# A change to a kernel

A Trainium2 kernel in Tile. Each change is traced through the code before it is run; then its result is given, and at the end why.

## The inputs

From the reference program:

~~~python
D_MODEL = 1024
BATCH = 1
SEQ = 1024
DEPTH = 2
N_MIXERS = 2
N_GLA = (DEPTH + 1) // 2
N_DIFF = DEPTH // 2
GLA_HEADS = 4
GLA_DK = D_MODEL // 2
GLA_DV = D_MODEL
GLA_HK = GLA_DK // GLA_HEADS
GLA_HV = GLA_DV // GLA_HEADS
GLA_GATE_RANK = 16
GLA_TAU = 16.0
GLA_CHUNK = 64
DIFF_HEADS = 8
DIFF_HEAD_DIM = D_MODEL // (2 * DIFF_HEADS)
Q_BLOCK = 128
D_FF = -(-8 * D_MODEL // (3 * 256)) * 256
NORM_EPS = 1e-6
SUBLN_EPS = 1e-5
kernel_name = "hybrid_gla_diffattn_swiglu"
_drawn_inputs = setup_inputs
def setup_inputs(seed: int = 0) -> dict:
    key = jax.random.key(seed)
    ks = jax.random.split(key, 20)
    D = D_MODEL
    def w(k, shape, fan_in):
        return jax.random.normal(k, shape, jnp.float32) * fan_in ** -0.5
    def gain(k, shape):
        return 1.0 + 0.02 * jax.random.normal(k, shape, jnp.float32)
    gla_in_w = 2 * GLA_DK + 2 * GLA_DV
    return {
        "x": jax.random.normal(ks[0], (BATCH, SEQ, D), jnp.float32),
        "gla_w_in": w(ks[1], (N_GLA, D, gla_in_w), D),
        "gla_w_gate_a": w(ks[2], (N_GLA, D, GLA_GATE_RANK), D),
        "gla_w_gate_b": w(ks[3], (N_GLA, GLA_GATE_RANK, GLA_DK), GLA_GATE_RANK),
        "gla_b_gate": 0.1 * jax.random.normal(ks[4], (N_GLA, GLA_DK), jnp.float32),
        "gla_norm": gain(ks[5], (N_GLA, GLA_HV)),
        "gla_w_out": w(ks[6], (N_GLA, GLA_DV, D), GLA_DV),
        "diff_w_in": w(ks[7], (N_DIFF, D, 3 * D), D),
        "diff_lam_q1": 0.1 * jax.random.normal(ks[8], (N_DIFF, DIFF_HEAD_DIM), jnp.float32),
        "diff_lam_k1": 0.1 * jax.random.normal(ks[9], (N_DIFF, DIFF_HEAD_DIM), jnp.float32),
        "diff_lam_q2": 0.1 * jax.random.normal(ks[10], (N_DIFF, DIFF_HEAD_DIM), jnp.float32),
        "diff_lam_k2": 0.1 * jax.random.normal(ks[11], (N_DIFF, DIFF_HEAD_DIM), jnp.float32),
        "diff_norm": gain(ks[12], (N_DIFF, 2 * DIFF_HEAD_DIM)),
        "diff_w_out": w(ks[13], (N_DIFF, D, D), D),
        "norm_mixer": gain(ks[14], (DEPTH, D)),
        "norm_ffn": gain(ks[15], (DEPTH, D)),
        "ffn_w_in": w(ks[16], (DEPTH, D, 2 * D_FF), D),
        "ffn_w_out": w(ks[17], (DEPTH, D_FF, D), D_FF),
        "norm_final": gain(ks[18], (D,)),
    }
def setup_inputs(seed=0):
    import zlib
    import numpy as np
    out = dict(_drawn_inputs(seed))
    spreads = {}
    factors = {'gla_norm': 3.797,
     'diff_lam_k1': 8.0,
     'diff_lam_q2': 8.0,
     'diff_norm': 6.419,
     'norm_ffn': 2.761,
     'norm_final': 2.902}
    for name, (base, spread) in spreads.items():
        noise = np.random.default_rng([zlib.crc32(name.encode()), seed]).standard_normal(out[name].shape)
        drawn = base * np.exp(spread * noise) if base else spread * noise
        out[name] = __import__('jax').numpy.asarray(drawn.astype(out[name].dtype))
    for name, factor in factors.items():
        out[name] = (out[name] * factor).astype(out[name].dtype)
    return out
~~~

## The kernel

This version passes the check below. Parts that the changes do not touch are left out, as marked.

~~~python
import math
from contextlib import ExitStack
import concourse.bass as bass
import concourse.tile as tile
from concourse import mybir
from concourse._compat import with_exitstack
F32 = mybir.dt.float32
F32R = mybir.dt.float32r
BF16 = mybir.dt.bfloat16
U8 = mybir.dt.uint8
AF = mybir.ActivationFunctionType
ALU = mybir.AluOpType
AX = mybir.AxisListType
P = 128
S = 1024
D = 1024
KD = D // P
NH = 2
HT = S // NH
GH = 4
CPH = HT // P
# ... lines 22 to 33 left out
LEVELS = (64, 32, 16, 8, 4, 2, 1)
LAMBDA_INIT = 0.8 - 0.6 * math.exp(-0.3 * 1)
def merge(main, filler):
# ... lines 37 to 40 left out
    for i, f in enumerate(main):
        out.append(f)
# ... lines 43 to 48 left out
        self.tiles = tiles
# ... lines 50 to 56 left out
def trunk_kernel(ctx: ExitStack, tc: tile.TileContext, xT, gin, gv, ga, gb, gout,
                 din, dv, dout, fin, foutc, foutd, vecs, lamv, outT):
    nc = tc.nc
    mm = nc.tensor.matmul
    const = ctx.enter_context(tc.tile_pool(name="const", bufs=1))
    xpool = ctx.enter_context(tc.tile_pool(name="xpool", bufs=1))
    hpool = ctx.enter_context(tc.tile_pool(name="hpool", bufs=1))
    tmp = ctx.enter_context(tc.tile_pool(name="tmp", bufs=2))
    ident = const.tile([P, P], F32, name="ident")
    identb = const.tile([P, P], BF16, name="identb")
    ones = const.tile([P, P], F32, name="ones")
    cmask = const.tile([P, P], BF16, name="cmask")
    vec = const.tile([P, 48], F32, name="vec")
    neglam = const.tile([P, 1], F32, name="neglam")
    gdiff = const.tile([P, 1], F32, name="gdiff")
# ... lines 72 to 81 stand in the diff
    nc.vector.memset(eps5, 1e-5)
    nc.gpsimd.affine_select(out=ident, in_=ones, pattern=[[-1, P]], base=0, channel_multiplier=1,
                            compare_op=ALU.is_equal, fill=0.0)
    nc.vector.tensor_copy(out=identb, in_=ident)
    nc.vector.memset(cmask, 0.0)
    nc.gpsimd.affine_select(out=cmask, in_=cmask, pattern=[[-1, P]], base=0, channel_multiplier=1,
                            compare_op=ALU.is_ge, fill=-1e30)
    dots = const.tile([P, 2], F32, name="dots")
    def lam_consts():
        lamb = tmp.tile([P, HT], F32, name="sq", bufs=2)[:, :256].rearrange("p (a b) -> p a b", a=4)
        nc.scalar.dma_start(out=lamb, in_=lamv.partition_broadcast(P))
        pr = tmp.tile([P, HT], F32, name="sq", bufs=2)[:, :128].rearrange("p (a b) -> p a b", a=2)
        for i in range(2):
            nc.vector.tensor_tensor(out=pr[:, i, :], in0=lamb[:, 2 * i, :], in1=lamb[:, 2 * i + 1, :], op=ALU.mult)
        nc.vector.reduce_sum(out=dots, in_=pr, axis=AX.X)
        nc.scalar.activation(out=dots, in_=dots, func=AF.Exp)
        nc.vector.tensor_tensor(out=neglam, in0=dots[:, 1:2], in1=dots[:, 0:1], op=ALU.subtract)
        nc.vector.tensor_scalar(out=neglam, in0=neglam, scalar1=-LAMBDA_INIT, scalar2=None, op0=ALU.add)
        nc.vector.tensor_scalar(out=gdiff, in0=vec[:, 42:43], scalar1=1.0 - LAMBDA_INIT, scalar2=None,
                                op0=ALU.mult)
    wpool = ctx.enter_context(tc.tile_pool(name="wpool", bufs=1))
# ... lines 103 to 105 left out
        for name, bufs in pools:
            PS[name] = pc.enter_context(tc.tile_pool(name=name, bufs=bufs, space=bass.MemoryType.PSUM,
                                                     reuse_waits="tile"))
    def bank(name="A"):
        return PS[name].tile([P, HT], F32, name=f"ps{name}")
    turn = {"i": 3}
    def raw_w():
        return wpool.tile([P, 1024], F32, name="wraw", bufs=2)
    def w_set(i):
        return [wpool.tile([P, 1024], F32R, name=f"w{i}{c}") for c in "hl"]
    def load_w(src):
        raw = raw_w()
        hi, lo = w_set(turn["i"])
        turn["i"] = (turn["i"] + 1) % NW
        nc.sync.dma_start(out=raw, in_=src)
        nc.scalar.copy(out=hi, in_=raw)
        tmp_last["w"] = nc.vector.tensor_tensor(out=lo, in0=raw, in1=hi.bitcast(F32), op=ALU.subtract).ins
        return hi, lo
    def split(hi, lo, src):
        ins = nc.scalar.copy(out=hi, in_=src)
        nc.vector.tensor_tensor(out=lo, in0=src, in1=hi.bitcast(F32), op=ALU.subtract)
        return ins
    def mm3(ps, ahi, alo, bhi, blo, start, stop):
        mm(ps, ahi, bhi, start=start, stop=False)
        mm(ps, ahi, blo, start=False, stop=False)
        mm(ps, alo, bhi, start=False, stop=stop)
    tmp_last = {}
    def exp_ln_table():
        return tc.keep_in_program_order(nc.scalar.preload_act_table_set("natural_log_exp_and_others"))
    def scratch(name):
        return tmp.tile([P, HT], F32, name=name, bufs=2 if name == "sq" else 1)
    def rstd_of(sqsum, n, eps, pool, rs=None, t=None, c=slice(0, HT)):
# ... lines 138 to 150 stand in the diff
            nc.scalar.activation(out=sq[:, c], in_=xt[k][s][:, c], func=AF.Square)
            if acc:
                tmp_last["sq"] = nc.vector.tensor_tensor(out=acc[:, c], in0=acc[:, c], in1=sq[:, c], op=ALU.add).ins
            acc = acc or sq
        return acc
    def rms_stats(s, rs=None):
        return rstd_of(squares(s, range(KD)), D, 1e-6, "A", rs)
    hh = [[None] * NH for _ in range(KD)]
    hl = [[None] * NH for _ in range(KD)]
    def norm_h(gcol, s):
        rs = rms_stats(s)
        for k in range(KD):
            t = tmp.tile([P, HT], F32, name="sq", bufs=2)
            nc.vector.scalar_tensor_tensor(out=t, in0=xt[k][s], scalar=vec[:, gcol + k:gcol + k + 1],
                                           in1=rs, op0=ALU.mult, op1=ALU.mult)
            hh[k][s] = hpool.tile([P, HT], F32R, name=f"hh{k}_{s}")
            hl[k][s] = hpool.tile([P, HT], F32R, name=f"hl{k}_{s}")
            split(hh[k][s], hl[k][s], t)
    def h_of(s):
        return [hh[k][s] for k in range(KD)], [hl[k][s] for k in range(KD)]
    def proj_half(w, s, ps):
        hi, lo = w
        for k in range(KD):
            mm3(ps, hi[:, k * P:(k + 1) * P], lo[:, k * P:(k + 1) * P], hh[k][s], hl[k][s],
                k == 0, k == KD - 1)
    def proj_group(items, s, more):
        for k in range(KD):
            more[k]()
            for (hi, lo), ps in items:
                mm3(ps, hi[:, k * P:(k + 1) * P], lo[:, k * P:(k + 1) * P], hh[k][s], hl[k][s],
                    k == 0, k == KD - 1)
    def out_half(wts, acts, s, m, ps=None):
        ps = bank() if ps is None else ps
# ... lines 184 to 186 left out
        nc.vector.tensor_tensor(out=xt[m][s], in0=xt[m][s], in1=ps, op=ALU.add)
    def first_weights(layer, s):
        w = []
        for i in range(2):
            raw = raw_w()
            nc.sync.dma_start(out=raw, in_=fin[layer, i * DFT])
            blk = []
            for j in range(2):
                hi, lo = [hpool.tile([P, HT], F32R, name=f"h{c}{2 * i + j}_{s}") for c in "hl"]
                split(hi, lo, raw[:, j * HT:(j + 1) * HT])
                blk += [(hi[:, o:o + P], lo[:, o:o + P]) for o in range(0, HT, P)]
            w.append(blk)
        return {"g": w[0], "u": w[1]}
    pcA = ExitStack()
# ... lines 201 to 214 stand in the diff
        nc.scalar.dma_start(out=gbt, in_=gb)
        attn = [gp.tile([P, HT], F32, name=f"attn{i}") for i in range(2)]
        g1 = {}
        umat = gp.tile([P, P], F32, name="umat")
        masks = {}
        tl = {}
        def load_gate():
            hi, lo = load_w(ga)
            v = lambda t: t.rearrange("p (k c) -> p k c", c=P)[:, :, 16:32]
            nc.vector.tensor_copy(out=v(hi), in_=v(lo))
            return hi
        def gate1_steps(w, s, ps):
            def one(k):
                for h in (hh[k][s], hl[k][s]):
# ... lines 229 to 237 stand in the diff
            emit(gate1_steps(load_gate(), s, ps))
            gate1_out(s, ps)
        def build_masks():
            nc.gpsimd.memset(umat, 1.0 / 16.0)
            nc.gpsimd.affine_select(out=umat, in_=umat, pattern=[[1, P]], base=0, channel_multiplier=-1,
# ... lines 243 to 249 stand in the diff
                mk = gp.tile([P, n], U8, name=f"mask{m}")
                if m == 0:
                    nc.gpsimd.affine_select(out=mf, in_=mf, pattern=[[0, CPH], [-1, P]], base=0,
                                            channel_multiplier=1, compare_op=ALU.is_equal, fill=0.0)
                else:
                    nb = P // (2 * m)
                    nc.gpsimd.affine_select(out=mf, in_=mf, pattern=[[0, CPH], [-2 * m, nb], [0, m]], base=0,
                                            channel_multiplier=1, compare_op=ALU.is_ge, fill=0.0)
                    nc.gpsimd.affine_select(out=mf, in_=mf, pattern=[[0, CPH], [2 * m, nb], [0, m]],
                                            base=m - 1, channel_multiplier=-1, compare_op=ALU.is_ge, fill=0.0)
                nc.gpsimd.tensor_copy(out=mk, in_=mf)
# ... lines 261 to 270 stand in the diff
                norm_h(0, 1)
        def norm_early():
            with tc.issue_after(tl["done", NU - 2].ins):
                norm_h(16, 0)
        def qkv_steps(u):
            s, h = divmod(u, GH)
            steps = []
            def qk(which, idx):
                w = load_w(gin[idx])
                ps = bank()
                proj_half(w, s, ps)
                qk_out(which, u, ps)
            def vstep(t, c):
                if t == 0:
                    c["w"] = [load_w(gv[h, i]) for i in range(2)]
                if t % 2 == 0:
                    c["ps"] = bank()
                    tl["v", u, t // 2] = gp.tile([P, 2, 256], F32, name=f"v{t // 2}", bufs=2)
                ps = c["ps"][:, (t % 2) * 256:(t % 2 + 1) * 256]
                o = t * P
                for k in range(KD):
                    hi, lo = c["w"][k // 4]
                    j = (k % 4) * 256
# ... lines 294 to 300 stand in the diff
                steps.append(lambda: qk("k", 4 + h))
            for t in range(CPH):
                steps.append(lambda t=t: vstep(t, cv))
            if u == GH:
                steps = [norm_late, lambda: gate1(1)] + steps
            return steps
        def r_steps(u):
            s, h = divmod(u, GH)
            def rstep(vt):
                w = load_w(gin[8 + 2 * h + vt])
# ... lines 311 to 317 stand in the diff
            s, h = divmod(u, GH)
            c = {}
            steps = []
            at = attn[u % 2]
            def gate():
                zp = bank("B")
                for t in range(CPH):
                    mm(zp[:, t * P:(t + 1) * P], g1[s][:, t * P:(t + 1) * P], gbt[:, h * P:(h + 1) * P],
                       start=True, stop=True)
                e = work()
                nc.scalar.activation(out=e, in_=zp, func=AF.Abs)
                nc.scalar.activation(out=e, in_=e, func=AF.Exp, scale=-1.0)
                nc.scalar.activation(out=e, in_=e, func=AF.Ln, bias=1.0)
                gk = work()
                nc.vector.scalar_tensor_tensor(out=gk, in0=zp, scalar=0.0, in1=e, op0=ALU.min, op1=ALU.subtract)
                bp = bank("B")
                for t in range(CPH):
                    mm(bp[:, t * P:(t + 1) * P], gk[:, t * P:(t + 1) * P], umat, start=True, stop=True)
                tl["b", u] = gp.tile([P, HT], F32, name="b", bufs=2)
                nc.scalar.copy(out=tl["b", u], in_=bp)
            tl["gate", u] = gate
            def level(m):
                q, k, b = tl["q", u], tl["k", u], tl["b", u]
                v4 = lambda t: t.rearrange("p (n two m) -> p n two m", two=2, m=m)
                bv, qv, kv, av = v4(b), v4(q), v4(k), v4(at)
# ... lines 343 to 366 stand in the diff
                for t in range(CPH):
                    sl = slice(t * P, (t + 1) * P)
                    mm(ps[:, sl], k[:, sl], q[:, sl], start=True, stop=True)
                nc.vector.copy_predicated(out=at, mask=masks[0], data=ps)
            def kdec():
                k, b = tl["k", u], tl["b", u]
                c["n"] = CPH if s == 0 else CPH - 1
                kd = work()
                b3 = b.rearrange("p (c t) -> p c t", t=P)
                nc.vector.tensor_tensor(out=kd.rearrange("p (c t) -> p c t", t=P),
                                        in0=b3[:, :, P - 1:P].broadcast_to([P, CPH, P]), in1=b3, op=ALU.subtract)
                nc.scalar.activation(out=kd, in_=kd, func=AF.Exp)
                nc.vector.tensor_tensor(out=kd, in0=kd, in1=k, op=ALU.mult)
                tp = bank("B")
# ... lines 381 to 383 left out
                nc.scalar.copy(out=c["kdT"][:, :c["n"] * P], in_=tp[:, :c["n"] * P])
            def qdec():
                eb = work()
                nc.scalar.activation(out=eb, in_=tl["b", u], func=AF.Exp)
                c["last"] = gp.tile([P, CPH], F32, name="last", bufs=2)
                nc.vector.tensor_copy(out=c["last"], in_=eb.rearrange("p (c t) -> p c t", t=P)[:, :, P - 1])
                nc.vector.tensor_tensor(out=eb, in0=eb, in1=tl["q", u], op=ALU.mult)
                c["qe"] = eb
            def state():
                kdT, last = c["kdT"], c["last"]
                for t in range(c["n"]):
                    if t % 2 == 0:
                        kv = bank("B")
                    cc = s * CPH + t
                    kvp = kv[:, (t % 2) * 256:(t % 2 + 1) * 256]
                    mm(kvp, kdT[:, t * P:(t + 1) * P], tl["v", u, t // 2][:, t % 2, :], start=True, stop=True)
                    if t == CPH - 1:
                        st = gp.tile([P, 256], F32, name=f"sth{h}")
                    else:
                        st = gp.tile([P, 256], F32, name="st", bufs=3)
                    if cc == 0:
                        nc.vector.tensor_copy(out=st, in_=kvp)
                    else:
                        nc.vector.scalar_tensor_tensor(out=st, in0=tl["s", h, cc], scalar=last[:, t:t + 1],
                                                       in1=kvp, op0=ALU.mult, op1=ALU.add)
                    tl["s", h, cc + 1] = st
            def outp(vt):
                ps = bank("B")
                vs = slice(vt * P, (vt + 1) * P)
                for t in range(CPH):
                    cc = s * CPH + t
                    sl = slice(t * P, (t + 1) * P)
                    mm(ps[:, sl], tl["v", u, t // 2][:, t % 2, vs], at[:, sl], start=True, stop=cc == 0)
                    if cc > 0:
                        mm(ps[:, sl], tl["s", h, cc][:, vs], c["qe"][:, sl], start=False, stop=True)
                o = work()
                nc.scalar.copy(out=o, in_=ps)
                c["o", vt] = o
            def norm():
                for vt in range(2):
                    nc.scalar.activation(out=tl["r", u, vt], in_=tl["r", u, vt], func=AF.Silu)
                with tc.issue_after(exp_ln_table().ins):
                    norm2()
            def norm2():
                acc = tmp.tile([P, HT], F32, name="sqacc", bufs=1)
                sq = tmp.tile([P, HT], F32, name="sq", bufs=2)
                nc.scalar.activation(out=acc, in_=c["o", 0], func=AF.Square)
                nc.scalar.activation(out=sq, in_=c["o", 1], func=AF.Square)
                nc.vector.tensor_tensor(out=acc, in0=acc, in1=sq, op=ALU.add)
                rs = rstd_of(acc, 256, 1e-6, "B")
                for vt in range(2):
                    o = c["o", vt]
                    nc.vector.scalar_tensor_tensor(out=o, in0=o, scalar=vec[:, 40 + vt:41 + vt],
                                                   in1=tl["r", u, vt], op0=ALU.mult, op1=ALU.mult)
                    nc.vector.tensor_tensor(out=o, in0=o, in1=rs, op=ALU.mult)
                    oh = gp.tile([P, HT], F32R, name=f"oh{vt}", bufs=2)
                    ol = gp.tile([P, HT], F32R, name=f"ol{vt}", bufs=2)
                    tl["done", u] = split(oh, ol, o)
                    tl["on", u, vt] = (oh, ol)
            steps.append(lambda: level(64))
            steps.append(kdec)
            steps.append(lambda: level(32))
            steps.append(qdec)
            steps.append(lambda: level(16))
            steps.append(state)
            for m in (8, 4, 2, 1):
                steps.append(lambda m=m: level(m))
            steps.append(diag)
            for vt in range(2):
                steps.append(lambda vt=vt: outp(vt))
            steps.append(norm)
            return steps
        def out_steps(*us):
            s = us[0] // GH
            c = {}
            def one(m):
                if m == 0:
                    c["w"] = [load_w(gout[(2 * (u % GH) + i) * P:(2 * (u % GH) + i + 1) * P, :])
# ... lines 462 to 471 stand in the diff
        build_masks()
        lam_consts()
        emit(qkv_steps(0))
        NU = NH * GH
        units = [unit_steps(0)]
        tl["gate", 0]()
        for u in range(NU):
            fill = r_steps(u)
            if u == NU - 1:
                o = out_steps(u - 2, u - 1)
                fill += o[:3] + [norm_early] + o[3:]
            elif 0 < u < NU - 2:
                fill += out_steps(u - 1)
            if u + 1 < NU:
                fill += qkv_steps(u + 1)
            spare["s"] = {0: 1, 1: 1, 2: 1, 4: 0, 5: 0, 6: 0}.get(u)
            st = units[u]
            if u + 1 < NU:
                units.append(unit_steps(u + 1))
                if u + 1 == GH:
                    fill.append(tl["gate", u + 1])
                else:
                    st = st[:7] + [tl["gate", u + 1]] + st[7:]
            emit(merge(st, fill))
# ... lines 496 to 498 left out
    def swiglu(layer, gcol, first_w, last, first=0):
        a, b = first, 1 - first
        KH = KD // 2
        JS = range(KH)
        ND = 2
        tt = nc.vector.tensor_tensor
        with ExitStack() as pc:
            fp = pc.enter_context(tc.tile_pool(name=f"fp{layer}", bufs=1, reuse_waits="tile"))
            acts, W, st, B, c = {}, {0: first_w}, {}, {}, {}
            def ftile(name, shape=HT, dt=F32, bufs=1):
                return fp.tile([P, shape], dt, name=name, bufs=bufs)
# ... lines 510 to 517 left out
            def split_blocks(i, raw):
                hi, lo = w_set(i)
                split(hi, lo, raw)
                return blocks(hi, lo, KD)
            def prep_gate(f):
                raw = load_raw(f)
                g = split_blocks(0, raw)
                W[f] = {"raw_g": raw, "A11": g[:KH], "A12": g[KH:]}
            def prep_up(f):
# ... lines 527 to 532 left out
                w["A22"] = blocks(u[:, :n], u[:, n:], KH)
                tt(out=rg[:, :n], in0=rg[:, :n], in1=ru[:, :n], op=ALU.subtract)
                tt(out=ru[:, :n], in0=ru[:, :n], in1=ru[:, n:], op=ALU.add)
                tt(out=ru[:, n:], in0=ru[:, n:], in1=rg[:, :n], op=ALU.subtract)
                s12 = split_blocks(1, ru)
                tt(out=rg[:, n:], in0=rg[:, n:], in1=ru[:, n:], op=ALU.subtract)
                s34 = split_blocks(2, rg)
                w["S1"], w["S2"], w["S3"], w["S4"] = s12[:KH], s12[KH:], s34[:KH], s34[KH:]
            def prep_direct(f):
                W[f] = {"g": split_blocks(0, load_raw(f)), "u": split_blocks(1, load_raw(DFT + f))}
            def direct(f, s, ks, hs):
                pg, pu = bank("B"), bank("B")
                n = len(ks)
                for i, k in enumerate(ks):
                    for ps, w in ((pg, W[f]["g"]), (pu, W[f]["u"])):
                        mm3(ps, *w[k], *hs[k], i == 0, i == n - 1)
                return pg, pu
# ... lines 550 to 553 left out
            def prod(ps, f, wn, bn, cont=False):
                for i, ((ah, al), (bh, bl)) in enumerate(zip(W[f][wn], B[bn])):
                    s = i == 0 and not cont
                    mm(ps, ah, bh, start=s, stop=False, skip_group_check=cont)
                    mm(ps, ah, bl, start=False, stop=False, skip_group_check=cont)
                    mm(ps, al, bh, start=False, stop=i == KH - 1, skip_group_check=cont)
            def p1(f):
                d = st[f] = {}
                d["A"] = bank("B")
                prod(d["A"], f, "A11", "B11")
                d["p1"] = tmp.tile([P, HT], F32, name="rs", bufs=1)
                tmp_last["p1"] = nc.scalar.copy(out=d["p1"], in_=d["A"]).ins
            def p2(f):
                d = st[f]
                prod(d["A"], f, "A12", "B21", cont=True)
                d["sg"] = silu_tile()
                nc.scalar.activation(out=d["sg"], in_=d["A"], func=AF.Silu)
            def p4(f):
                d = st[f]
                d["D"] = bank("B")
                prod(d["D"], f, "A22", "T4")
            def p6(f):
                d = st[f]
                d["B"] = bank("B")
                prod(d["B"], f, "S2", "T2")
                d["u2"] = scratch("sq")
                tt(out=d["u2"], in0=d["p1"], in1=d["B"], op=ALU.add)
            def p5(f):
                d = st[f]
                d["C"] = bank("B")
                prod(d["C"], f, "S1", "T1")
                d["p5"] = scratch("sqacc")
                tmp_last["p5"] = nc.scalar.copy(out=d["p5"], in_=d["C"]).ins
            def p7(f):
                d = st[f]
                prod(d["B"], f, "S3", "T3", cont=True)
                d["u3"] = scratch("sq")
                tt(out=d["u3"], in0=d["p1"], in1=d["B"], op=ALU.add)
                tt(out=d["p1"], in0=d["u3"], in1=d["D"], op=ALU.add)
                finish(f, a, d["p1"], d["sg"])
            def p3(f):
                d = st[f]
                prod(d["C"], f, "S4", "B22", cont=True)
                tt(out=d["u2"], in0=d["u2"], in1=d["C"], op=ALU.add)
                tmp_last["silu"] = nc.scalar.activation(out=d["u2"], in_=d["u2"], func=AF.Silu).ins
                tt(out=d["u3"], in0=d["u3"], in1=d["p5"], op=ALU.add)
                finish(f, b, d["u3"], d["u2"])
            def finish(f, s, up, gate):
                g, r = divmod(f, 4)
                e = ftile(f"e{c.setdefault('e', 0) % 4}")
                c["e"] += 1
                tt(out=e, in0=up, in1=gate, op=ALU.mult)
# ... lines 606 to 609 left out
            def slots(g):
                ft = lambda ns: [[ftile(f"t{n}{x}{j}", dt=F32R) for x in "hl"] for n in ns for j in JS]
                ht = lambda ks, s: [[hpool.tile([P, HT], F32R, name=f"h{x}{k}_{s}") for x in "hl"] for k in ks]
                if g % 2 == 0:
                    t = ht(range(2, KD), a) + ft((2, 3))
# ... lines 615 to 619 left out
            def stash_steps(g):
                R = {}
                sub = nc.gpsimd.tensor_tensor
                def load():
                    X[g] = slots(g)
                    R.update(zip(("B11", "B12", "B21", "B22"),
                                 [wpool.tile([P, 1024], F32, name=f"w4{x}") for x in "hl"] +
                                 [ftile(f"raw{i}", 1024) for i in range(2)]))
                    for i, n in enumerate(("B11", "B12", "B21", "B22")):
                        nc.sync.dma_start(out=R[n], in_=stash[g][:, i * 1024:(i + 1) * 1024])
                def sp(n, j):
# ... lines 631 to 634 left out
                    with tc.issue_after(tmp_last["S"]):
                        go()
                def comb(n, x, y):
                    dst = {"T1": "B11", "T3": "B12", "T2": "B22", "T4": "B21"}[n]
                    sub(out=R[dst], in0=R[x], in1=R[y], op=ALU.subtract)
# ... lines 640 to 644 left out
            def chunk_load(g, i):
                raw, sm = raw_w(), ftile("sums", 1024)
# ... lines 647 to 651 left out
                op(out=s3, in0=a11, in1=a21, op=ALU.subtract)
                op(out=s2, in0=s1, in1=a11, op=ALU.subtract)
                op(out=s4, in0=a12, in1=s2, op=ALU.subtract)
                return raw, sm
            def chunk(g, i, loaded=None):
                raw, sm = loaded or chunk_load(g, i)
                w = SB[g, i] = {}
                def put(names, hi, lo, o, src):
                    n = len(names) * CW
                    ins = split(hi[:, o:o + n], lo[:, o:o + n], src)
                    for k, nm in enumerate(names):
                        w[nm] = blocks(hi, lo, 2, o + k * CW)
                    if names[0] == "S3":
                        tmp_last["S"] = ins.ins
# ... lines 666 to 669 left out
                else:
# ... lines 671 to 674 left out
                    put(("S4", "S1"), *[hpool.tile([P, HT], F32R, name=f"h{x}{i}_{b}") for x in "hl"], 0,
# ... lines 676 to 680 left out
            def oprod(g, i, n, pools, c=slice(0, HT)):
                wn, xn, bk, tg = PR[n]
                cont = n not in (1, 5, 2)
                if not cont:
                    PB[g, i, bk] = bank(pools[bk])
                ps = PB[g, i, bk][:, c]
                for j, ((ah, al), (bh, bl)) in enumerate(zip(SB[g, i][wn], X[g][xn])):
                    s = j == 0 and not cont
                    bh, bl = bh[:, c], bl[:, c]
                    mm(ps, ah, bh, start=s, stop=False, skip_group_check=cont)
                    mm(ps, ah, bl, start=False, stop=False, skip_group_check=cont)
                    mm(ps, al, bh, start=False, stop=j == 1, skip_group_check=cont)
                for o, s in tg:
                    tt(out=xt[i + o][s][:, c], in0=xt[i + o][s][:, c], in1=ps, op=ALU.add)
            def direct_weights(half):
                w = [[], []]
                for f in range(2):
                    raw = raw_w()
                    nc.sync.dma_start(out=raw, in_=foutd[layer, f])
                    for mh in range(2):
# ... lines 701 to 703 left out
                        else:
                            t = [hpool.tile([P, HT], F32R, name=f"h{x}{KH + k}_{b}") for x in "hl"]
                        split(*t, raw[:, mh * HT:(mh + 1) * HT])
                        w[mh].append(t)
                return w
            def direct_acts(s):
                for j in range(2):
                    if s == a:
                        hi, lo = [hpool.tile([P, HT], F32R, name=f"h{x}{j}_{a}") for x in "hl"]
                    else:
                        hi, lo = [ftile(f"e{2 * j + i}", dt=F32R) for i in range(2)]
# ... lines 715 to 718 left out
            def direct_outp(w, s, ms):
                for m in ms:
                    ps = bank()
# ... lines 722 to 724 left out
                    tt(out=xt[m][s], in0=xt[m][s], in1=ps, op=ALU.add)
            def t_tiles(n, j):
                if n == 1:
                    return [hpool.tile([P, HT], F32R, name=f"h{x}{j}_{b}") for x in "hl"]
                return [ftile(f"t{n}{x}{j}", dt=F32R) for x in "hl"]
            def whole(t, k):
                nc.gpsimd.tensor_tensor(out=t, in0=hh[k][a].bitcast(F32), in1=hl[k][a].bitcast(F32), op=ALU.add)
                return t
            def normed(k, t):
                nc.vector.scalar_tensor_tensor(out=t, in0=xt[k][b], scalar=vec[:, gcol + k:gcol + k + 1],
                                               in1=c["rs"], op0=ALU.mult, op1=ALU.mult)
                return t
            def w_temp(i):
                return [wpool.tile([P, 1024], F32, name=f"w{i}{x}") for x in "hl"]
            def norm_b():
                with tc.issue_after(tmp_last["sq"]):
                    c["t1"] = [whole(ftile(f"t4h{j}"), j) for j in JS]
                    c["t4"] = [whole(ftile(f"t3l{j}"), KH + j) for j in JS]
                h = {}
                c["t2"] = [t[:, o:o + HT] for t in w_temp(2) for o in (0, HT)]
                for j in JS:
                    h[KH + j] = [hpool.tile([P, HT], F32R, name=f"h{x}{KH + j}_{b}") for x in "hl"]
                    split(*h[KH + j], normed(KH + j, c["t2"][j]))
                c["t3"] = [t[:, o:o + HT] for t in w_temp(4) for o in (0, HT)]
                for j in JS:
                    h[j] = ftile(f"t3h{j}", dt=F32R), ftile(f"t4l{j}", dt=F32R)
                    split(*h[j], normed(j, c["t3"][j]))
                B["B22"] = [h[KH + j] for j in JS]
                return h
            def combos():
                t1, t2, t3, t4 = c["t1"], c["t2"], c["t3"], c["t4"]
                for j in JS:
                    tt(out=t1[j], in0=t3[j], in1=t1[j], op=ALU.subtract)
                    nc.gpsimd.tensor_tensor(out=t3[j], in0=t2[j], in1=t3[j], op=ALU.subtract)
                    tt(out=t2[j], in0=t2[j], in1=t1[j], op=ALU.subtract)
                    nc.gpsimd.tensor_tensor(out=t4[j], in0=t4[j], in1=t2[j], op=ALU.subtract)
            def t_split(n):
                B[f"T{n}"] = [t_tiles(n, j) for j in JS]
# ... lines 763 to 772 stand in the diff
                    direct_out(f, a, *ps[f])
            for f in (1, 0):
                direct_out(f, b, *direct(f, b, list(range(KH, KD)) + list(JS), h))
            prep_gate(ND)
            prep_up(ND)
            combos()
            t_split(2)
            p1(ND)
            p6(ND)
            t_split(1)
            p2(ND)
            with tc.issue_after(tmp_last["p1"]):
                t_split(4)
            p5(ND)
            with tc.issue_after(tmp_last["p1"]):
                t_split(3)
            p4(ND)
            p7(ND)
            p3(ND)
            for f in list(range(ND + 1, DFT - 3)) + [DFT - 2, DFT - 1, DFT - 3]:
# ... lines 793 to 806 left out
            with tc.issue_after(tmp_last["p5"]):
                chunk(0, 0, c0)
            emit(s0[1:NA])
            with tc.issue_after(tmp_last["p5"]):
                direct_outp(wd, a, range(3))
                emit(s0[NA:])
                direct_outp(wd, a, range(3, KD))
# ... lines 814 to 821 left out
            for t, g, i, n in order:
# ... lines 823 to 830 left out
                oprod(g, i, n, {"u": "B", "v": "A", "w": "A"})
# ... lines 832 to 838 left out
            with tc.issue_after(tmp_last["silu"]):
                pre = exp_ln_table()
            with tc.issue_after(pre.ins):
                last(lambda: direct_outp(wd, b, range(KD)),
                     lambda n, *c: [oprod(NG - 1, i, n, {"v": "B"}, *c) for i in range(4)])
    def to_attention(direct, blocks):
        for n in (5, 3):
            blocks(n)
        norm_h(8, 0)
        direct()
    swiglu(0, 16, first0, to_attention)
    pcA.close()
    with ExitStack() as pc:
        turn["i"] = 3
        ap = pc.enter_context(tc.tile_pool(name="ap", bufs=1, reuse_waits="tile"))
        psum(pc, ("S", 2), ("O", 1), ("C", 1), ("A", 2))
# ... lines 855 to 858 left out
        tl = {}
        scale = 64 ** -0.5
        def dproj_steps(n):
            cq, ck, cv = {}, {}, {}
            def qstep(s):
                if "w" not in cq:
                    cq["w"] = load_w(din[n])
                ps = bank()
                proj_half(cq["w"], s, ps)
                for m in range(2):
                    src = ps[64 * m:64 * m + 64, :]
                    hi = ap.tile([P, HT], F32R, name=f"qh{m}", bufs=2)
                    nc.scalar.copy(out=hi[0:64, :], in_=src)
                    nc.scalar.copy(out=hi[64:128, :], in_=src)
                    nc.vector.tensor_tensor(out=ql[s][m][0:64, :], in0=src, in1=hi[0:64, :].bitcast(F32),
                                            op=ALU.subtract)
                    tl["q", n, s, m] = (hi, ql[s][m])
            def kstep(s):
                if "w" not in ck:
                    ck["w"] = load_w(din[DH + n])
                ps = bank()
                proj_half(ck["w"], s, ps)
                for m in range(2):
                    src = ps[64 * m:64 * m + 64, :]
                    kk = ap.tile([P, HT], F32R, name=f"kk{m}", bufs=3)
                    nc.scalar.copy(out=kk[0:64, :], in_=src)
                    nc.vector.tensor_tensor(out=kk[64:128, :], in0=src, in1=kk[0:64, :].bitcast(F32),
                                            op=ALU.subtract)
                    tl["k", n, s, m] = kk
            def vstep(t):
                if t == 0:
                    cv["w"] = [load_w(dv[n // 2, i]) for i in range(2)]
                    tl["v", n // 2] = ap.tile([P, 8, 256], F32, name="vd", bufs=1)
                if t % 2 == 0:
                    cv["ps"] = bank()
                ps = cv["ps"][:, (t % 2) * 256:(t % 2 + 1) * 256]
                s, o = t // CPH, (t % CPH) * P
                for k in range(KD):
                    hi, lo = cv["w"][k // 4]
                    j = (k % 4) * 256
                    mm3(ps, hh[k][s][:, o:o + P], hl[k][s][:, o:o + P], hi[:, j:j + 256], lo[:, j:j + 256],
                        k == 0, k == KD - 1)
                if t % 2 == 1:
                    nc.scalar.copy(out=tl["v", n // 2][:, t - 1:t + 1, :].rearrange("p a b -> p (a b)"),
# ... lines 903 to 907 left out
        def att_steps(n, s):
            v = n % 2
            c = {}
            def scores(i):
                W = (i + 1) * P
                o = (i % CPH) * P
                sums = []
                for m in range(2):
                    qh, qlo = tl["q", n, s, m]
# ... lines 917 to 942 left out
            def values(i):
# ... lines 944 to 946 left out
                for b0 in range(0, i + 1, 4):
                    nb = min(4, i + 1 - b0)
# ... lines 949 to 957 left out
            def dnorm():
                if (n, s) == (DH - 1, 0):
                    o, sq, rs, t = [hpool.tile([P, HT], F32, name=f"h{x}_0") for x in ("h4", "l4", "h5", "l5")]
                else:
                    o, sq, rs, t = scratch("sqacc"), scratch("sq"), None, None
                nc.scalar.copy(out=o, in_=c["op"])
                nc.scalar.activation(out=sq, in_=o, func=AF.Square)
                rs = rstd_of(sq, 128, 1e-5, "C", rs, t)
                nc.vector.scalar_tensor_tensor(out=o, in0=o, scalar=gdiff, in1=rs, op0=ALU.mult, op1=ALU.mult)
                if n == DH - 1:
                    oh, ol = [hpool.tile([P, HT], F32R, name=f"h{x}{7 - s}_0") for x in "hl"]
                else:
                    i = 2 * s + 1 if n == DH - 2 else 2 * (n % 2) + s
                    oh, ol = [ap.tile([P, HT], F32R, name=f"do{x}{i}") for x in "hl"]
# ... lines 972 to 984 left out
                        wout["ps"] = PS["S"].tile([P, S], F32, name="sp")
# ... lines 986 to 1019 left out
        for i, (blk, fill, tail, after) in enumerate(blocks):
# ... lines 1021 to 1032 left out
    outs = iter([wpool.tile([P, 1024], F32, name=f"w{i}{x}") for i in range(NW) for x in "hl"] +
                [hpool.tile([P, HT], F32, name=f"h{x}{k}_1") for k in range(2, KD) for x in "hl"])
# ... lines 1035 to 1050 left out
    def finish(direct, blocks):
        cols = slice(0, HT // 2), slice(HT // 2, HT)
        spare = [[hpool.tile([P, HT], F32, name=f"h{x}{k}_1") for x in "hl"] for k in range(2)]
        rs = rms_stats(1)
# ... lines 1055 to 1057 left out
        acc = squares(0, range(KD // 2, KD))
# ... lines 1059 to 1061 left out
        rs = [rstd_of(acc, D, 1e-6, "A", *spare[0], c=cols[0])]
# ... lines 1063 to 1068 left out
def _layout(i):
# ... lines 1070 to 1081 left out
    out["gin"] = mtiles(np.concatenate([gw[:, :1024], gw[:, 2048:]], axis=1))
# ... lines 1083 to 1099 left out
    col = lambda v: v.reshape(-1, P).T
# ... lines 1101 to 1110 left out
def kernel(**inputs):
# ... lines 1112 to 1119 left out
    for name in _ORDER:
        a = lay[name]
        arrays[f"in_{name}"] = a
        args.append(nc.dram_tensor(f"in_{name}", a.shape, _mybir.dt.from_np(a.dtype), kind="ExternalInput").ap())
    args.append(nc.dram_tensor("out_0", (D, S), _mybir.dt.float32, kind="ExternalOutput").ap())
# ... lines 1125 to 1128 left out
~~~

## The check

Each version is built for the chip and then run in the instruction-level simulator with its race detector on. The run must end, and the outputs must be finite and agree with the reference within bounds. A version can fail by a data race, a semaphore race, a deadlock, NaN or inf, wrong values, a read of memory that it has not written, or a refusal by the build. The simulator fills memory that was never written with NaN and refuses most reads of bytes that still belong to an earlier tile. Tile gives a tile its slot at its first write; tiles of one tag take their slots in the order in which the code first writes them, while other ready work may be reordered; a deadlock over slots is found when the kernel is built.

## Change 1, to the kernel above

~~~diff
--- before.py
+++ after.py
@@ -72,10 +72,9 @@
     eps6 = const.tile([P, 1], F32, name="eps6")
     eps5 = const.tile([P, 1], F32, name="eps5")
     xt = [[xpool.tile([P, HT], F32, name=f"x{k}_{s}") for s in range(NH)] for k in range(KD)]
-    def load_x(s):
-        for k in range(KD):
+    def load_x(s, ks=range(KD)):
+        for k in ks:
             nc.sync.dma_start(out=xt[k][s], in_=xT[k * P:(k + 1) * P, s * HT:(s + 1) * HT])
-    load_x(0)
     nc.scalar.dma_start(out=vec, in_=vecs)
     nc.vector.memset(ones, 1.0)
     nc.vector.memset(eps6, 1e-6)
@@ -138,13 +137,14 @@
         ps = bank(pool)[:, c]
         mm(ps, ones, sqsum[:, c], start=True, stop=True)
         rs = (rs or scratch("rs"))[:, c]
-        t = (t or scratch("sq"))[:, c]
+        rstd_chain(ps, rs, (t or scratch("sq"))[:, c], n, eps)
+        return rs
+    def rstd_chain(ps, rs, t, n, eps):
         nc.scalar.activation(out=rs, in_=ps, func=AF.Ln, scale=1.0 / n, bias=eps6 if eps == 1e-6 else eps5)
         tmp_last["rs"] = nc.scalar.activation(out=rs, in_=rs, func=AF.Exp, scale=-0.5).ins
         nc.vector.scalar_tensor_tensor(out=t, in0=ps, scalar=n * eps, in1=rs, op0=ALU.add, op1=ALU.mult)
         nc.vector.scalar_tensor_tensor(out=t, in0=t, scalar=-0.5 / n, in1=rs, op0=ALU.mult, op1=ALU.mult)
         nc.vector.scalar_tensor_tensor(out=rs, in0=t, scalar=1.5, in1=rs, op0=ALU.add, op1=ALU.mult)
-        return rs
     def squares(s, ks, acc=None, c=slice(0, HT)):
         for k in ks:
             sq = scratch("sq") if acc else scratch("sqacc")
@@ -201,14 +201,12 @@
     psum(pcA, ("A", 3), ("B", 5))
     with ExitStack() as pc:
         gp = pc.enter_context(tc.tile_pool(name="gp", bufs=1))
-        with tc.issue_after(nc.scalar.preload_act_table_set("natural_log_exp_and_others").ins):
-            norm_h(0, 0)
         spare = {"s": None, "i": 0}
         def work():
             if spare["s"] is None:
                 return gp.tile([P, HT], F32, name="u", bufs=5)
-            i = spare["i"] = (spare["i"] + 1) % 22
-            if i >= 16:
+            i = spare["i"] = (spare["i"] + 1) % 21
+            if i >= 15:
                 return gp.tile([P, HT], F32, name="u", bufs=5)
             return hpool.tile([P, HT], F32, name="u", tag=f"h{'hl'[i % 2]}{i // 2}_{spare['s']}")
         gbt = gp.tile([P, 512], F32, name="gbt")
@@ -229,9 +227,36 @@
                     mm(ps, w[:, k * P:(k + 1) * P], h, start=k == 0 and h is hh[k][s],
                        stop=k == KD - 1 and h is hl[k][s])
             return [lambda k=k: one(k) for k in range(KD)]
+        scale = {}
+        def first_tokens(k):
+            x, g = xt[k][0], vec[:, k:k + 1]
+            hh[k][0], hl[k][0] = [hpool.tile([P, HT], F32R, name=f"h{c}{k}_0") for c in "hl"]
+            nc.scalar.mul(hh[k][0], x, g)
+            nc.vector.scalar_tensor_tensor(out=hl[k][0], in0=x, scalar=g, in1=hh[k][0].bitcast(F32), op0=ALU.mult,
+                                           op1=ALU.subtract)
+            scale["acc"] = squares(0, [k], scale.get("acc"))
+        def first_scale():
+            acc = scale["acc"]
+            scale["row"] = rstd_of(acc, D, 1e-6, "A", hpool.tile([P, HT], F32, name="hl7_1"))
+            ps = bank("B")[:, :CPH]
+            for t in range(CPH):
+                mm(ps[:, t:t + 1], acc[:, t * P:(t + 1) * P], ones[:, :1], start=True, stop=True)
+            scale["col"], t = [gp.tile([P, CPH], F32, name=f"scale{i}") for i in range(2)]
+            rstd_chain(ps, scale["col"], t, D, 1e-6)
+        def scaled(out, ps, s, f=None):
+            if s == 0:
+                if f is None:
+                    nc.vector.tensor_tensor(out=out, in0=ps, in1=scale["row"], op=ALU.mult)
+                else:
+                    nc.vector.scalar_tensor_tensor(out=out, in0=ps, scalar=f, in1=scale["row"], op0=ALU.mult,
+                                                   op1=ALU.mult)
+            elif f is None:
+                nc.scalar.copy(out=out, in_=ps)
+            else:
+                nc.scalar.mul(out, ps, f)
         def gate1_out(s, ps):
             g1[s] = gp.tile([P, HT], F32, name="g1")
-            nc.vector.tensor_copy(out=g1[s], in_=ps)
+            scaled(g1[s], ps, s)
             nc.vector.memset(g1[s][32:33, :], 1.0)
         def gate1(s):
             ps = bank()
@@ -243,7 +268,7 @@
                                     compare_op=ALU.is_ge, fill=0.0)
             for a in attn:
                 nc.gpsimd.memset(a, 0.0)
-            for m in LEVELS + (0,):
+            for m in LEVELS[2:] + (0,):
                 n = 512 if m == 0 else 256
                 mf = work()[:, :n]
                 nc.gpsimd.memset(mf, 1.0)
@@ -261,10 +286,7 @@
                 masks[m] = mk
         def qk_out(which, u, ps):
             t = gp.tile([P, HT], F32, name=which, bufs=2)
-            if which == "q":
-                nc.scalar.mul(t, ps, 128 ** -0.5)
-            else:
-                nc.scalar.copy(out=t, in_=ps)
+            scaled(t, ps, u // GH, 128 ** -0.5 if which == "q" else None)
             tl[which, u] = t
         def norm_late():
             with tc.issue_after(tl["done", GH - 2].ins):
@@ -294,7 +316,12 @@
                     mm3(ps, hh[k][s][:, o:o + P], hl[k][s][:, o:o + P], hi[:, j:j + 256], lo[:, j:j + 256],
                         k == 0, k == KD - 1)
                 if t % 2 == 1:
-                    nc.scalar.copy(out=tl["v", u, t // 2].rearrange("p a b -> p (a b)"), in_=c["ps"])
+                    v = tl["v", u, t // 2]
+                    if s == 0:
+                        for i in range(2):
+                            nc.scalar.mul(v[:, i, :], c["ps"][:, i * 256:(i + 1) * 256], scale["col"][:, t - 1 + i:t + i])
+                    else:
+                        nc.scalar.copy(out=v.rearrange("p a b -> p (a b)"), in_=c["ps"])
             cv = {}
             if u > 0:
                 steps.append(lambda: qk("q", h))
@@ -311,7 +338,7 @@
                 ps = bank()
                 proj_half(w, s, ps)
                 t = gp.tile([P, HT], F32, name=f"sr{vt}")
-                nc.scalar.copy(out=t, in_=ps)
+                scaled(t, ps, s)
                 tl["r", u, vt] = t
             return [lambda vt=vt: rstep(vt) for vt in range(2)]
         def unit_steps(u):
@@ -343,24 +370,36 @@
                 n = HT // (2 * m)
                 mid = bv[:, :, 0, m - 1:m].broadcast_to([P, n, m])
                 L = work()
-                Lv = v4(L)
+                if m >= 32:
+                    L0, L1 = [L[:, i:i + 256].rearrange("p (n m) -> p n m", m=m) for i in (0, 256)]
+                else:
+                    L0, L1 = [v4(L)[:, :, i, :] for i in range(2)]
                 ps = bank("B")
-                nc.vector.tensor_tensor(out=Lv[:, :, 1, :], in0=bv[:, :, 1, :], in1=mid, op=ALU.subtract)
+                nc.vector.tensor_tensor(out=L1, in0=bv[:, :, 1, :], in1=mid, op=ALU.subtract)
                 if m > 1:
-                    nc.vector.tensor_tensor(out=Lv[:, :, 0, :], in0=mid, in1=bv[:, :, 0, :], op=ALU.subtract)
+                    nc.vector.tensor_tensor(out=L0, in0=mid, in1=bv[:, :, 0, :], op=ALU.subtract)
                     nc.scalar.activation(out=L, in_=L, func=AF.Exp)
-                    nc.vector.tensor_tensor(out=Lv[:, :, 0, :], in0=Lv[:, :, 0, :], in1=kv[:, :, 0, :], op=ALU.mult)
+                    nc.vector.tensor_tensor(out=L0, in0=L0, in1=kv[:, :, 0, :], op=ALU.mult)
                     st = L
                 else:
-                    nc.scalar.activation(out=Lv[:, :, 1, :], in_=Lv[:, :, 1, :], func=AF.Exp)
+                    nc.scalar.activation(out=L1, in_=L1, func=AF.Exp)
                     st = k
-                nc.vector.tensor_tensor(out=Lv[:, :, 1, :], in0=Lv[:, :, 1, :], in1=qv[:, :, 1, :], op=ALU.mult)
+                nc.vector.tensor_tensor(out=L1, in0=L1, in1=qv[:, :, 1, :], op=ALU.mult)
                 nb = n // CPH
+                w = lambda t: t.rearrange("p (n m) -> p n m", m=m)
                 for t in range(CPH):
-                    mm(ps[:, t * 64:(t + 1) * 64].rearrange("p (n m) -> p n m", m=m),
-                       st[:, t * P:(t + 1) * P], Lv[:, t * nb:(t + 1) * nb, 1, :], start=True, stop=True)
-                w = lambda t: t.rearrange("p (n m) -> p n m", m=m)
-                nc.vector.copy_predicated(out=av[:, :, 1, :], mask=w(masks[m]), data=w(ps[:, :256]))
+                    ns = slice(t * nb, (t + 1) * nb)
+                    if m >= 32:
+                        mm(w(ps[:64, t * 64:(t + 1) * 64]), L[:, t * 64:(t + 1) * 64], L1[:, ns, :], start=True, stop=True)
+                    else:
+                        mm(w(ps[:, t * 64:(t + 1) * 64]), st[:, t * P:(t + 1) * P], L1[:, ns, :],
+                           start=True, stop=True)
+                if m >= 32:
+                    for i in range(nb):
+                        nc.vector.tensor_copy(out=av[2 * m * i:2 * m * i + m, i::nb, 1, :],
+                              in_=w(ps[:, :256])[m * i:m * i + m, i::nb, :])
+                else:
+                    nc.vector.copy_predicated(out=av[:, :, 1, :], mask=w(masks[m]), data=w(ps[:, :256]))
             def diag():
                 q, k = tl["q", u], tl["k", u]
                 ps = bank("B")
@@ -462,10 +501,17 @@
                               for u in us for i in range(2)]
                 out_half(c["w"], [tl["on", u, vt] for u in us for vt in range(2)], s, m)
             return [lambda m=m: one(m) for m in range(KD)]
-        w0 = [load_gate(), load_w(gin[0]), load_w(gin[4])]
+        nc.scalar.preload_act_table_set("natural_log_exp_and_others")
+        w0 = []
+        for k in range(KD):
+            load_x(0, [k])
+            first_tokens(k)
+            if k in (1, 3, 5):
+                w0.append(load_gate() if k == 1 else load_w(gin[0 if k == 3 else 4]))
         load_x(1)
         pss = [bank() for _ in range(3)]
         proj_group(list(zip(w0[1:], pss[1:])), 0, gate1_steps(w0[0], 0, pss[0]))
+        first_scale()
         gate1_out(0, pss[0])
         qk_out("q", 0, pss[1])
         qk_out("k", 0, pss[2])
@@ -763,10 +809,11 @@
                 for j in JS:
                     split(*B[f"T{n}"][j], c[f"t{n}"][j])
             prep_direct(1)
-            c["rs"] = rms_stats(b, ftile(f"t2l{KH - 1}"))
             h = [(hh[k][a], hl[k][a]) for k in range(KD)]
             B["B11"], B["B21"] = h[:KH], h[KH:]
-            ps = [direct(f, a, range(KD), h) for f in range(ND)]
+            ps = [direct(0, a, range(KD), h)]
+            c["rs"] = rms_stats(b, ftile(f"t2l{KH - 1}"))
+            ps.append(direct(1, a, range(KD), h))
             h = norm_b()
             with tc.issue_after(tmp_last["rs"]):
                 for f in range(ND):
~~~

### Trace

1. The hunks, in order.
   - `load_x` takes `ks`, and the early `load_x(0)` goes.
   - `rstd_of` is split, with its arithmetic moved to `rstd_chain`.
   - The early preload and `norm_h(0, 0)` go. `work()` cycles 21 with 15 spare hpool tags.
   - New `first_tokens`, `first_scale` and `scaled` touch the tags `hh{k}_0`, `hl{k}_0`, `hl7_1`, `sqacc`, `sq`, `scale0`, `scale1`, and the PSUM tags `psA` and `psB`.
   - `gate1_out` and `qk_out` call `scaled`. Masks 64 and 32 go.
   - `vstep` scales the first half's values by `scale["col"]`, and `rstep` uses `scaled`.
   - `level` packs `L` for `m >= 32` and copies blocks instead of using a mask.
   - The start sequence loads and processes x per k, then runs `proj_group`, `first_scale` and the outputs.
   - In `swiglu`, `rms_stats` moves between the two `direct` calls.

2. `load_x` and x. `xt[k][0]` is now written by `load_x(0, [k])` just before `first_tokens(k)` reads it, for k = 0 to 7, so all eight tiles are written. `load_x(1)` still follows. `vec` is loaded by `nc.scalar.dma_start(out=vec, in_=vecs)` before the first read of `vec[:, k:k + 1]`. Both orders come from tracked tile accesses.

3. `rstd_chain`. Its arguments are `ps`, `rs` and `t`, already sliced, and the five instructions are the old ones. `rstd_of` returns `rs`. In `first_scale` all three have shape [128, 4], and `eps6` is [128, 1]. The Newton step is unchanged.

4. `work()`. Is `hl7_1` handed out as scratch while it holds the row scale? The spare index reaches at most 14, and 14 gives `"hl"[0]` and 14 // 2 = 7, which is `hh7`. Index 15 would be `hl7`, and it now takes the `u` tag. Indices 15 to 20 are six uses of `u`, as 16 to 21 were. The next owner of `hl7_1` is `norm_h(0, 1)` in `norm_late`, traced in `qkv_steps(4)` at u = 3, after `r_steps(3)` has placed the last reads of `scale["row"]` in the same fill. The tag is safe.

5. `first_tokens`. `nc.scalar.mul(hh[k][0], x, g)` writes the rounded product, and VectorE computes x·g − hh from SBUF inputs at partition 0. ScalarE takes a per-partition [128, 1] scale, as the Trainium skill's ScalarE page gives for scale and bias. `squares(0, [k], scale.get("acc"))` makes `sqacc` at k = 0; for k = 1 to 7 it writes `sq` and adds into `sqacc`. No other printed line takes `sqacc` before `first_scale`, so the sum is complete there and still held.

6. Mathematics of the late scale. The row factor is a per-token number, equal on all partitions because the ones matrix sums over partitions. It multiplies the q, k, gate and r projections, whose free axis is the token. For v the token is the partition: `acc[:, t * P:(t + 1) * P]` as the stationary operand with `ones[:, :1]` gives one column per chunk. At t = 1, i = 0 takes column 0 and i = 1 takes column 1; at t = 3 they are columns 2 and 3. The four `start=True` matmuls share a bank, but clearing bits keeps the data, and nothing accumulates. The values agree.

7. `level` at m = 64: n = 4, nb = 1. `L0` is columns 0–255, so chunk t's stationary block is 64 keys and the output is partitions 0–63. The copy fills `av[0:64, 0::1, 1, :]`. At m = 32: n = 8, nb = 2. Chunk t holds two blocks of 32 keys. For i = 1, source partitions 32–63 and column blocks 1, 3, 5, 7 go to destination partitions 64–95, which are the keys of the second 64-token block. Only written PSUM is read. At m = 16 and below the views equal the old `Lv` slices, and masks 16, 8, 4, 2, 1 and 0 are still built, so no missing mask is read.

8. The start sequence and PSUM slots. `psum(pcA, ("A", 3), ("B", 5))` gives `psA` three slots, eight banks in all with B. `pss = [bank() for _ in range(3)]` uses the default name `"A"`. `proj_group` at k = 0 first writes `pss[0]` through the gate step, then `pss[1]` and `pss[2]`. The three slots are now held.

9. Next comes `first_scale()`. It calls `rstd_of(acc, D, 1e-6, "A", ...)`, and inside that `ps = bank(pool)[:, c]` is a fourth `psA` tile, first written by `mm(ps, ones, sqsum[:, c], ...)`. Which of the earlier three is free by then? A slot is freed only when all accessors of its tile are done.
   - `pss[0]` is read by `gate1_out(0, pss[0])`, that is `in0=ps, in1=scale["row"]`.
   - `pss[1]` is read by `qk_out("q", 0, pss[1])` with u // GH = 0, so it too reads `scale["row"]`.
   - `pss[2]` is read by `qk_out("k", 0, pss[2])`, with the same operand.

10. Where does `scale["row"]` come from? `rstd_chain` writes it, starting with the Ln that reads the fourth `psA` tile. That tile's matmul waits for a slot, each slot waits for a reader, each reader waits for the row, and the row waits for that matmul.

11. Could the fourth tile take its slot earlier? Its matmul depends only on `sqacc`, which is ready before the projections end. But tiles of one tag are first written in the order of the code, and the first writes of `pss[0]`, `pss[1]` and `pss[2]` stand in `proj_group`, before `first_scale`. So the fourth is always fourth. The column sum beside it uses `bank("B")` and has free slots, so only the row's bank is caught. Before the change, `norm_h(0, 0)` used and released its A bank ahead of the three projections, and the readers needed no scale; that order is gone. The cycle closes on every schedule.

12. The moved `rms_stats(b, ...)`. `direct(0, ...)` and `direct(1, ...)` hold four B banks, while `rms_stats` takes one A bank whose readers need only its own chain. `norm_b` reads `c["rs"]` later, so nothing waits in a circle there. `preload_act_table_set` loses its `issue_after` block; the printed lines show no data that depended on it.

13. Weighing. Tags, masks, shapes and arithmetic hold. The fault found is certain and is met while the build assigns slots: three `psA` banks wait for a row scale that itself needs a fourth bank from the same three slots. The forecast is a deadlock over slots, found at build.

Verdict before the run: it deadlocks (chance of passing: 3 in 100).

### Result

The version deadlocked.

~~~text
DeadlockException: Deadlock detected!
Tile psA_281 (needed by I-282, InstMatmult from kernel.py::138) is waiting for a slot of tag 'psA' (without tag= or offset=, a tile's tag is its name) of pool 'A' (bufs=3); all of that tag's slots are held by psA_213, psA_214, psA_215.
Tile w1h_688 (needed by I-691, InstTensorCopy from kernel.py::120) is waiting for a slot of tag 'w1h' (without tag= or offset=, a tile's tag is its name) of pool 'wpool' (bufs=1); all of that tag's slots are held by w1h_358.
Tile wraw_750 (needed by I-753, InstDMACopy from kernel.py::119) is waiting for a slot of tag 'wraw' (without tag= or offset=, a tile's tag is its name) of pool 'wpool' (bufs=2); all of that tag's slots are held by wraw_687, wraw_744.
Tile w2h_745 (needed by I-748, InstTensorCopy from kernel.py::120) is waiting for a slot of tag 'w2h' (without tag= or offset=, a tile's tag is its name) of pool 'wpool' (bufs=1); all of that tag's slots are held by w2h_364.
If the tiles on a line above must be live at the same time, raise bufs= for their tag or give some of them another tag.
  line 1172, in kernel: with _tile.TileContext(nc) as tc:
~~~

## Trying a fix

Steps 8 to 11 found it: psA_281, written by the ones matmul for I-282, is the fourth A bank, and psA_213, psA_214, psA_215 are `pss`. The w1h, wraw and w2h lines likely queue behind it. The row sum needs a bank outside A; B is idle there.

~~~diff
--- before.py
+++ after.py
@@ -238,5 +238,5 @@
         def first_scale():
             acc = scale["acc"]
-            scale["row"] = rstd_of(acc, D, 1e-6, "A", hpool.tile([P, HT], F32, name="hl7_1"))
+            scale["row"] = rstd_of(acc, D, 1e-6, "B", hpool.tile([P, HT], F32, name="hl7_1"))
             ps = bank("B")[:, :CPH]
             for t in range(CPH):
~~~

The row sum takes one of five B banks and the column sum a second; both need only `sqacc` and are released by their own `rstd_chain`. The row then lets the three readers free `pss`. The first gate comes later in program order. No space is added. What remains is a fault hidden so far, in the packed levels, the scratch cycle or the moved `rms_stats`; the trace of those holds up, so a pass is likely. Chance of passing: 88 in 100.

The patched version passed the check.

The pass confirms that moving the row sum to pool `B` cures the fault and that no second one was hidden for the check; the patched version was not run on a chip. It does not show which of the other hunks would pass alone. The patch takes back no part of the change: for a while the row and column sums hold two of the five `B` slots, and a later `B` tile may have to wait for one of them. No other printed place needs mending.

## Why change 1 failed

The deciding rule is Tile's: tiles of one tag are first written in code order, and a slot is released only after all accessors of its tile. A reader that needs the result of a later tile of that tag therefore cannot release an earlier one when tiles with such readers fill the tag.

Before the change, the `bank()` of `norm_h(0, 0)` was written and read ahead of `pss`, and the readers of `pss` needed no scale.

On a chip. The build stops while the instructions are being ordered, so no program exists and nothing reaches a chip.

The trace in hindsight. The forecast was right, and by the real cause: steps 9, 10 and 11 decide the case and hold. Recounted: A has 3 slots and B has 5; three `pss` tiles plus one make four; nb is 1 at m = 64 and 2 at m = 32; spare index 14 names `hh7`.

The definition of `psum` is partly left out, but the message's count of three slots confirms step 8. Step 11's claim that `B` has free slots is borne out by the pass of the patched version, which differs from the failing one only in the pool name.

To carry over. When a scale is moved from before a group of projections to their evacuation, count the PSUM slots of the tag that computes the scale: if the projections' tiles fill that tag, are first written before the tile for the scale, and each have a reader that needs the scale, that tile can never get a slot. The same count applies to any tag of an SBUF or PSUM pool whose held tiles all wait for a later tile of that tag.
